# Seven-product gate projection in one FFN block, and a longer delay before the hidden tiles of two blocks are transposed

A Trainium2 kernel in Tile, reviewed for correctness before it was run.

## The reference

~~~python
import jax, jax.numpy as jnp
from jax import lax
import numpy as np
D_MODEL = 1024
BATCH = 1
SEQ = 256
DEPTH = 1
CHUNK = 64
Q_BLOCK = 128
FOX_HEAD_DIM = 128
N_FOX_HEADS = D_MODEL // FOX_HEAD_DIM
FOX_WIDTH = N_FOX_HEADS * FOX_HEAD_DIM
SGU_GROUP_DIM = 128
N_SGU_GROUPS = D_MODEL // SGU_GROUP_DIM
SGU_WIDTH = N_SGU_GROUPS * SGU_GROUP_DIM
SGU_LEN = 128
D_FF = 4 * D_MODEL
RMS_EPS = 1e-6
LN_EPS = 1e-5
COL_Q = 0
COL_K = COL_Q + FOX_WIDTH
COL_V = COL_K + FOX_WIDTH
COL_F = COL_V + FOX_WIDTH
COL_U = COL_F + N_FOX_HEADS
COL_SV = COL_U + SGU_WIDTH
COL_GA = COL_SV + SGU_WIDTH
COL_GB = COL_GA + D_MODEL
IN_WIDTH = COL_GB + D_MODEL
kernel_name = "fox_gmlp_gated_macaron_block"
def rmsnorm(x, g):
    xf = x.astype(jnp.float32)
    y = xf * lax.rsqrt(jnp.mean(xf * xf, axis=-1, keepdims=True) + RMS_EPS)
    return (y * g.astype(jnp.float32)).astype(x.dtype)
def swiglu(h, w_gate, w_up, w_down):
    return (jax.nn.silu(h @ w_gate) * (h @ w_up)) @ w_down
def forgetting_attention(q, k, v, f_logit, b_forget):
    B, S, H, D = q.shape
    nb = S // Q_BLOCK
    scale = 1.0 / np.sqrt(D).astype(np.float32)
    log_f = jax.nn.log_sigmoid(f_logit.astype(jnp.float32) + b_forget.astype(jnp.float32))
    c = jnp.cumsum(log_f, axis=1).transpose(0, 2, 1)
    kh = k.transpose(0, 2, 1, 3)
    vh = v.transpose(0, 2, 1, 3)
    qb = q.transpose(0, 2, 1, 3).reshape(B, H, nb, Q_BLOCK, D).transpose(2, 0, 1, 3, 4)
    cb = c.reshape(B, H, nb, Q_BLOCK).transpose(2, 0, 1, 3)
    k_pos = jnp.arange(S)
    def block(args):
        q_blk, c_blk, idx = args
        s = jnp.einsum('bhqd,bhkd->bhqk', q_blk, kh).astype(jnp.float32) * scale
        s = s + c_blk[..., :, None] - c[:, :, None, :]
        q_pos = idx * Q_BLOCK + jnp.arange(Q_BLOCK)
        s = jnp.where(k_pos[None, :] <= q_pos[:, None], s, -jnp.inf)
        p = jax.nn.softmax(s, axis=-1).astype(vh.dtype)
        return jnp.einsum('bhqk,bhkd->bhqd', p, vh)
    out = lax.map(block, (qb, cb, jnp.arange(nb)))
    return out.transpose(1, 0, 3, 2, 4).reshape(B, S, H * D)
def spatial_gating(u, v, ln_g, ln_b, w_s, b_s):
    B, S, W = v.shape
    G, C, L = N_SGU_GROUPS, SGU_GROUP_DIM, SGU_LEN
    vf = v.astype(jnp.float32).reshape(B, S, G, C)
    mu = jnp.mean(vf, axis=-1, keepdims=True)
    var = jnp.mean(jnp.square(vf - mu), axis=-1, keepdims=True)
    vn = ((vf - mu) * lax.rsqrt(var + LN_EPS)).reshape(B, S, W)
    vn = (vn * ln_g.astype(jnp.float32) + ln_b.astype(jnp.float32)).reshape(B, S // L, L, G, C)
    pos = jnp.arange(L)
    mask = (pos[None, :] // CHUNK) <= (pos[:, None] // CHUNK)
    w = jnp.where(mask[None], w_s.astype(jnp.float32), 0.0)
    mixed = jnp.einsum('gts,bnsgc->bntgc', w, vn) + b_s.astype(jnp.float32).T[None, None, :, :, None]
    return u * mixed.reshape(B, S, W).astype(u.dtype)
def setup_inputs(seed: int = 0) -> dict:
    key = jax.random.key(seed)
    ks = jax.random.split(key, 24)
    L, D, F = DEPTH, D_MODEL, D_FF
    nrm = lambda k, shape, fan_in: jax.random.normal(k, shape, jnp.float32) * (fan_in ** -0.5)
    gain = lambda k, shape: 1.0 + 0.05 * jax.random.normal(k, shape, jnp.float32)
    return {
        "x": jax.random.normal(ks[0], (BATCH, SEQ, D), jnp.float32),
        "ffn1_pre_g": gain(ks[1], (L, D)),
        "ffn1_w_gate": nrm(ks[2], (L, D, F), D),
        "ffn1_w_up": nrm(ks[3], (L, D, F), D),
        "ffn1_w_down": nrm(ks[4], (L, F, D), F),
        "ffn1_post_g": gain(ks[5], (L, D)),
        "mix_pre_g": gain(ks[6], (L, D)),
        "w_in": nrm(ks[7], (L, D, IN_WIDTH), D),
        "b_forget": jax.random.uniform(ks[8], (L, N_FOX_HEADS), jnp.float32, 2.0, 6.0),
        "sgu_ln_g": gain(ks[9], (L, SGU_WIDTH)),
        "sgu_ln_b": 0.02 * jax.random.normal(ks[10], (L, SGU_WIDTH), jnp.float32),
        "sgu_w_s": nrm(ks[11], (L, N_SGU_GROUPS, SGU_LEN, SGU_LEN), SGU_LEN),
        "sgu_b_s": 1.0 + 0.02 * jax.random.normal(ks[12], (L, N_SGU_GROUPS, SGU_LEN), jnp.float32),
        "w_out": nrm(ks[13], (L, D, D), D),
        "mix_post_g": gain(ks[14], (L, D)),
        "ffn2_pre_g": gain(ks[15], (L, D)),
        "ffn2_w_gate": nrm(ks[16], (L, D, F), D),
        "ffn2_w_up": nrm(ks[17], (L, D, F), D),
        "ffn2_w_down": nrm(ks[18], (L, F, D), F),
        "ffn2_post_g": gain(ks[19], (L, D)),
    }
def reference(x, ffn1_pre_g, ffn1_w_gate, ffn1_w_up, ffn1_w_down, ffn1_post_g,
              mix_pre_g, w_in, b_forget, sgu_ln_g, sgu_ln_b, sgu_w_s, sgu_b_s,
              w_out, mix_post_g, ffn2_pre_g, ffn2_w_gate, ffn2_w_up, ffn2_w_down,
              ffn2_post_g):
    B, S, D = x.shape
    H, HD = N_FOX_HEADS, FOX_HEAD_DIM
    for l in range(DEPTH):
        h = rmsnorm(x, ffn1_pre_g[l])
        x = x + 0.5 * rmsnorm(swiglu(h, ffn1_w_gate[l], ffn1_w_up[l], ffn1_w_down[l]), ffn1_post_g[l])
        h = rmsnorm(x, mix_pre_g[l])
        z = h @ w_in[l]
        q = z[..., COL_Q:COL_K].reshape(B, S, H, HD)
        k = z[..., COL_K:COL_V].reshape(B, S, H, HD)
        v = z[..., COL_V:COL_F].reshape(B, S, H, HD)
        f_logit = z[..., COL_F:COL_U]
        u_s = jax.nn.gelu(z[..., COL_U:COL_SV], approximate=False)
        v_s = jax.nn.gelu(z[..., COL_SV:COL_GA], approximate=False)
        gate_a = jax.nn.sigmoid(z[..., COL_GA:COL_GB])
        gate_b = jax.nn.sigmoid(z[..., COL_GB:IN_WIDTH])
        o_a = forgetting_attention(q, k, v, f_logit, b_forget[l])
        o_b = spatial_gating(u_s, v_s, sgu_ln_g[l], sgu_ln_b[l], sgu_w_s[l], sgu_b_s[l])
        merged = gate_a * o_a + gate_b * o_b
        x = x + rmsnorm(merged @ w_out[l], mix_post_g[l])
        h = rmsnorm(x, ffn2_pre_g[l])
        x = x + 0.5 * rmsnorm(swiglu(h, ffn2_w_gate[l], ffn2_w_up[l], ffn2_w_down[l]), ffn2_post_g[l])
    return x
_drawn_inputs = setup_inputs
def setup_inputs(seed=0):
    import zlib
    import numpy as np
    out = dict(_drawn_inputs(seed))
    spreads = {}
    factors = {'sgu_ln_g': 2.715, 'sgu_ln_b': 6.899, 'sgu_b_s': 5.957, 'ffn2_post_g': 3.609}
    for name, (base, spread) in spreads.items():
        noise = np.random.default_rng([zlib.crc32(name.encode()), seed]).standard_normal(out[name].shape)
        drawn = base * np.exp(spread * noise) if base else spread * noise
        out[name] = __import__('jax').numpy.asarray(drawn.astype(out[name].dtype))
    for name, factor in factors.items():
        out[name] = (out[name] * factor).astype(out[name].dtype)
    return out
~~~

## The kernel before

This version passed the check below.

~~~python
from contextlib import ExitStack
import numpy as np
import concourse.bass as bass
import concourse.tile as tile
from concourse import mybir
from concourse._compat import with_exitstack
F32 = mybir.dt.float32
F32R = mybir.dt.float32r
AF = mybir.ActivationFunctionType
ALU = mybir.AluOpType
AX = mybir.AxisListType
PSUM = bass.MemoryType.PSUM
P = 128
D = 1024
T = 256
NT = T // P
FF = 4096
NF = FF // P
KT = D // P
H = 8
HD = 128
RMS_EPS = 1e-6
LN_EPS = 1e-5
SCALE = 1.0 / float(np.sqrt(np.float32(HD)))
NB = 4
KEEP = 1
LAST = 3
HOLD = 2
WARM = 14
FORGET, SCORES, TURN = 5, 3, 3
FAST1 = {(b, "u") for b in range(1, NB)}
FAST2 = FAST1
FASTM = {"ga"}
@with_exitstack
def block(ctx: ExitStack, tc: tile.TileContext, a: dict, out: bass.AP):
    nc = tc.nc
    const = ctx.enter_context(tc.tile_pool(name="const", bufs=1))
    raws = ctx.enter_context(tc.tile_pool(name="raws", bufs=7))
    wts = ctx.enter_context(tc.tile_pool(name="wts", bufs=4))
    mid = ctx.enter_context(tc.tile_pool(name="mid", bufs=9))
    big = ctx.enter_context(tc.tile_pool(name="big", bufs=3))
    part = ctx.enter_context(tc.tile_pool(name="part", bufs=1))
    small = ctx.enter_context(tc.tile_pool(name="small", bufs=4))
    psum = ctx.enter_context(tc.tile_pool(name="psum", bufs=8, space=PSUM))
    def bank(name):
        return psum.tile([P, 512], F32, tag="ps", name=name)
    def mid_tile(shape, name):
        return mid.tile(shape, F32, tag="m", name=name)
    const.tile([P, 32], F32, name="pad0")
    x = const.tile([P, NT, D], F32, name="x")
    nc.sync.dma_start(out=x[:, 0, :], in_=a["x"][0])
    xT = const.tile([P, KT, NT, 2, P], F32R, name="xT")
    ident = const.tile([P, P], F32, name="ident")
    nc.sync.dma_start(out=ident, in_=a["ident"])
    power = const.tile([P, 4], F32, name="power")
    const.tile([P, 32], F32, name="pad1")
    nc.vector.memset(power, -0.5)
    def gain(*names, by=D):
        pair = raws.tile([P, 2048], F32, tag="raw", name=f"g_{names[0]}")
        gs = [pair[:, i * D:(i + 1) * D] for i in range(len(names))]
        for name, g in zip(names, gs):
            for c in range(0, D, by):
                nc.sync.dma_start(out=g[:, c:c + by], in_=a[name][:, c:c + by])
        return gs
    def split(hi, lo, src):
        return [nc.scalar.copy(out=hi, in_=src),
                nc.vector.tensor_tensor(out=lo, in0=src, in1=hi.bitcast(F32), op=ALU.subtract)]
    def in_order(instructions):
        last = {}
        for i in instructions:
            if i.ins.engine in last:
                tc.add_manual_dep(i.ins, last[i.ins.engine], mybir.DependencyInfo(
                    mybir.DependencyClass.NoSync, mybir.DependencyReason.DATA), reason="in_order")
            last[i.ins.engine] = i.ins.name
    def load(src, name, parts=1):
        raw = raws.tile([P, 2048], F32, tag="raw", name=f"raw_{name}")
        for c in range(0, 2048, 2048 // parts):
            cs = slice(c, c + 2048 // parts)
            nc.sync.dma_start(out=raw[:, cs], in_=src[:, cs])
        return raw
    def parts_of(raw, name, parts=1, trace=None):
        hi = wts.tile([P, 2048], F32R, tag="hi", name=f"hi_{name}")
        lo = wts.tile([P, 2048], F32R, tag="lo", name=f"lo_{name}")
        for c in range(0, 2048, 2048 // parts):
            cs = slice(c, c + 2048 // parts)
            done = split(hi[:, cs], lo[:, cs], raw[:, cs])
            if trace is not None:
                trace.append(done)
        return hi, lo
    def quarter(src, name, parts=1):
        return parts_of(load(src, name), name, parts)
    pending = []
    def later(n, fn):
        pending.append([n, fn])
    def tick():
        now = [e for e in pending if e[0] <= 1]
        pending[:] = [e for e in pending if e[0] > 1]
        for e in pending:
            e[0] -= 1
        for e in now:
            e[1]()
    def square_sum(srcs, name, trace=None, shared=True):
        ms = small.tile([P, 2], F32, tag="ms", name=f"ms_{name}")
        for c, src in enumerate(srcs):
            if shared and c == 1:
                junk = mid_tile([P, 512], f"junk_{name}{c}")
                done = nc.vector.scalar_tensor_tensor(out=junk, in0=src, scalar=1.0 / D, in1=src, op0=ALU.mult,
                                                      op1=ALU.mult, accum_out=ms[:, c:c + 1])
                if trace is not None:
                    trace.append(done)
                continue
            junk = small.tile([P, 512], mybir.dt.bfloat16, tag="junk", name=f"junk_{name}{c}", bufs=1)
            nc.scalar.activation(out=junk, in_=src, func=AF.Square, scale=1.0 / 32.0, accum_out=ms[:, c:c + 1])
        return ms
    def rstd(ms, name, trace=None):
        r = small.tile([P, 1], F32, tag="r", name=f"r_{name}")
        done = [nc.vector.tensor_scalar(out=r, in0=ms[:, 0:1], scalar1=ms[:, 1:2], scalar2=RMS_EPS, op0=ALU.add,
                                        op1=ALU.add),
                nc.gpsimd.tensor_tensor(out=r, in0=r, in1=power[:, 0:1], op=ALU.pow)]
        if trace is not None:
            trace.extend(done)
        return r
    def halves(v):
        return [v[:, c * 512:(c + 1) * 512] for c in range(2)]
    def to_xT(t, c, src, name):
        ps = bank(f"tp_{name}{t}{c}")
        for i in range(4):
            nc.tensor.transpose(out=ps[:, i * P:(i + 1) * P], in_=src[:, i * P:(i + 1) * P], identity=ident)
        dst = xT[:, c * 4:c * 4 + 4, t]
        return split(dst[:, :, 0, :], dst[:, :, 1, :], ps.rearrange("p (k c) -> p k c", c=P))
    def normed(t, c, r, g, name):
        hn = mid_tile([P, 512], f"hn_{name}{t}{c}")
        return hn, nc.vector.scalar_tensor_tensor(out=hn, in0=halves(x[:, t])[c], scalar=r, in1=g[c], op0=ALU.mult,
                                                  op1=ALU.mult)
    def pre_norm(t, g, name):
        r = rstd(square_sum(halves(x[:, t]), f"{name}{t}"), f"{name}{t}")
        hs = [normed(t, c, r, halves(g), name)[0] for c in range(2)]
        def go():
            for c in range(2):
                to_xT(t, c, hs[c], name)
        return go
    def post_norm(t, ys, g, half, name):
        ms = square_sum(ys, f"{name}{t}", shared=False)
        ygs = []
        for c in range(2):
            yg = mid_tile([P, 512], f"yg_{name}{t}{c}")
            nc.vector.scalar_tensor_tensor(out=yg, in0=ys[c], scalar=half, in1=halves(g)[c], op0=ALU.mult, op1=ALU.mult)
            ygs.append(yg)
        r = rstd(ms, f"{name}{t}")
        for xc, yg in zip(halves(x[:, t]), ygs):
            nc.vector.scalar_tensor_tensor(out=xc, in0=yg, scalar=r, in1=xc, op0=ALU.mult, op1=ALU.add)
    def wide(ps, lhs):
        top = ps.rearrange("p (t a c) -> p t a c", a=2, c=P)[:, :, 0, :]
        for k in range(KT):
            hi, lo = lhs(k)
            nc.tensor.matmul(ps, lhsT=hi, rhs=xT[:, k], start=k == 0, stop=False, skip_group_check=True)
            nc.tensor.matmul(top, lhsT=lo, rhs=xT[:, k, :, 0, :], start=False, stop=k == KT - 1, skip_group_check=True)
    def wide_sum(ps, name, scale=1.0):
        pv = ps.rearrange("p (t a c) -> p t a c", a=2, c=P)
        n = pv.shape[1]
        low = mid_tile([P, n, P], f"low_{name}")
        nc.scalar.activation(out=low, in_=pv[:, :, 1, :], func=AF.Copy, scale=scale)
        s = mid_tile([P, n, P], f"s_{name}")
        if scale == 1.0:
            nc.vector.tensor_tensor(out=s, in0=pv[:, :, 0, :], in1=low, op=ALU.add)
        else:
            nc.vector.scalar_tensor_tensor(out=s, in0=pv[:, :, 0, :], scalar=scale, in1=low, op0=ALU.mult, op1=ALU.add)
        return s
    def proj(ps, t, w, kh, i, n):
        for k in range(i * 4 // n, (i + 1) * 4 // n):
            hi, lo = [v[:, k * 512:(k + 1) * 512] for v in w]
            for q, (xs, v) in enumerate(((0, hi), (0, lo), (1, hi))):
                nc.tensor.matmul(ps, lhsT=xT[:, kh * 4 + k, t, xs, :], rhs=v, start=kh == 0 and k == 0 and q == 0,
                                 stop=kh == 1 and k == 3 and q == 2)
    def section(src, name, done, first=None, within=None):
        for c in range(2):
            pss = [bank(f"{name}{t}{c}") for t in range(NT)]
            for kh in range(2):
                early = first and (c, kh) == (0, 0)
                w = first[kh] if first and c == 0 else quarter(src[c, kh], f"{name}{c}{kh}")
                for i in range(2):
                    if early:
                        for j in range(2):
                            if (i, j) == (1, 1):
                                within()
                            proj(pss[i], i, w, kh, j, 2)
                    else:
                        for t in range(NT):
                            proj(pss[t], t, w, kh, i, 2)
                    if kh == 1 and i == 1:
                        for t in range(NT):
                            done(t, c, pss[t])
                    yield
    def section_by_tile(src, name, done, parts=1):
        ws = {}
        for t in range(NT):
            for c in range(2):
                for kh in range(2):
                    if (c, kh) not in ws:
                        ws[c, kh] = quarter(src[c, kh], f"{name}{c}{kh}", parts)
                ps = bank(f"{name}{t}{c}")
                for kh in range(2):
                    proj(ps, t, ws[c, kh], kh, 0, 1)
                    if kh == 1:
                        done(t, c, ps)
                    yield
    def sums(name):
        kept = big.tile([P, NT, 2, 512], F32, tag="b", name=f"kept_{name}")
        for t in range(NT):
            for c in range(2):
                hi, lo = [xT[:, c * 4:c * 4 + 4, t, i, :].bitcast(F32) for i in range(2)]
                nc.vector.tensor_tensor(out=kept[:, t, c].rearrange("p (k c) -> p k c", c=P), in0=hi, in1=lo, op=ALU.add)
        a11, a12, a21, a22 = [kept[:, i, j] for i in range(2) for j in range(2)]
        parts = part.tile([P, 4, 4, 2, P], F32R, tag="p", name=f"parts_{name}")
        v = []
        for i, (p, q, op) in enumerate(((a21, a22, ALU.subtract), (0, a11, ALU.subtract), (a11, a21, ALU.subtract),
                                        (a12, 1, ALU.add))):
            p, q = [v[z] if isinstance(z, int) else z for z in (p, q)]
            v.append(mid_tile([P, 512], f"sum_{name}{i}"))
            nc.vector.tensor_tensor(out=v[i], in0=p, in1=q, op=op)
            split(parts[:, i, :, 0, :], parts[:, i, :, 1, :], v[i].rearrange("p (k c) -> p k c", c=P))
        return parts
    def fast(src, name, parts, done, dma):
        def get(c, kh):
            return load(src[c, kh], f"{name}{c}{kh}")
        def lhs_x(kh, t):
            return lambda k, xs: xT[:, kh * 4 + k, t, xs, :]
        def lhs_s(i):
            return lambda k, xs: parts[0][:, i, k, xs, :]
        def product(ps, lhs, raw, nm, start):
            w = parts_of(raw, f"{name}{nm}")
            for k in range(4):
                hi, lo = [z[:, k * 512:(k + 1) * 512] for z in w]
                for q, (xs, z) in enumerate(((0, hi), (0, lo), (1, hi))):
                    nc.tensor.matmul(ps, lhsT=lhs(k, xs), rhs=z, start=start and k == 0 and q == 0,
                                     stop=k == 3 and q == 2, skip_group_check=True)
        def add(out, p, q):
            nc.vector.tensor_tensor(out=out, in0=p, in1=q, op=ALU.add)
        def mixed(nm, p, q, op):
            o = mid_tile([P, 512], f"{name}{nm}")
            nc.vector.tensor_tensor(out=o, in0=p, in1=q, op=op)
            return o
        def two(first, second):
            raw = get(*first)
            nc.gpsimd.dma_start(out=raw, in_=src[second], accum_op=ALU.add)
            return raw
        b11 = get(0, 0)
        a = bank(f"{name}A")
        product(a, lhs_x(0, 0), b11, "p1", True)
        p1 = mid_tile([P, 512], f"{name}p1")
        nc.scalar.copy(out=p1, in_=a)
        yield
        if dma:
            t1 = two((1, 0), (0, 0))
        else:
            b12 = get(1, 0)
            add(b11, b11, b12)
            t1 = b11
        c = bank(f"{name}C")
        product(c, lhs_s(0), t1, "p5", True)
        yield
        b22 = get(1, 1)
        add(b11, t1, b22)
        b = bank(f"{name}B")
        product(b, lhs_s(1), b11, "p6", True)
        u2 = mixed("u2", b, p1, ALU.add)
        w = mixed("w", c, u2, ALU.subtract)
        yield
        b21 = get(0, 1)
        product(a, lhs_x(1, 0), b21, "p2", False)
        done(0, 0, a)
        yield
        product(c, lhs_s(3), b22, "p3", False)
        add(b11, b11, b21)
        if not dma:
            add(b12, b12, b22)
        done(0, 1, mixed("y01", c, u2, ALU.subtract))
        yield
        d = bank(f"{name}D")
        product(d, lhs_s(2), two((1, 0), (1, 1)) if dma else b12, "p7", True)
        done(1, 1, mixed("y11", w, d, ALU.subtract))
        yield
        product(d, lhs_x(1, 1), b11, "p4", False)
        done(1, 0, mixed("y10", d, u2, ALU.add))
        yield
    marks = {}
    def ffn(n, quick, done, before=None, after=None, first=None, within=None):
        gs, us, dn = a[f"g{n}"], a[f"u{n}"], a[f"dn{n}"]
        hTs, ys, downs, sgs = {}, {}, {}, {}
        def down(f, t, cs=(0, 1)):
            if f not in downs:
                w = quarter(dn[f // 2], f"d{n}_{f}")
                for i in range(2):
                    downs[f + i] = [v[:, i * 1024:(i + 1) * 1024] for v in w]
            if t not in ys:
                ys[t] = [bank(f"y{n}_{t}{c}") for c in range(2)]
            hi, lo = downs[f]
            for q, (xs, w) in enumerate(((0, hi), (0, lo), (1, hi))):
                for c in cs:
                    nc.tensor.matmul(ys[t][c], lhsT=hTs[f // 4][:, f % 4, t, xs, :], rhs=w[:, c * 512:(c + 1) * 512],
                                     start=f == 0 and q == 0, stop=f == NF - 1 and q == 2)
        def gate_done(b):
            def go(t, c, y):
                sg = mid_tile([P, 512], f"sg{n}_{b}{t}{c}")
                nc.scalar.activation(out=sg, in_=y, func=AF.Silu)
                sgs[t, c] = sg
            return go
        def up_done(b):
            def go(t, c, y):
                h = sgs[t, c]
                nc.vector.tensor_tensor(out=h, in0=y, in1=h, op=ALU.mult)
                def turn():
                    f4 = 2 * b + c
                    if f4 not in hTs:
                        hTs[f4] = big.tile([P, 4, NT, 2, P], F32R, tag="b", name=f"hT{n}_{f4}")
                    ps = bank(f"hp{n}_{b}{t}{c}")
                    for i in range(4):
                        nc.tensor.transpose(out=ps[:, i * P:(i + 1) * P], in_=h[:, i * P:(i + 1) * P], identity=ident)
                    marks[n, f4] = split(hTs[f4][:, :, t, 0, :], hTs[f4][:, :, t, 1, :],
                                         ps.rearrange("p (i c) -> p i c", c=P))[1]
                later(2, turn)
            return go
        side, parts = [], []
        for b in range(NB):
            steps = []
            for src, kind, fn in ((gs[b], "g", gate_done(b)), (us[b], "u", up_done(b))):
                nm = f"{kind}{n}_{b}"
                if (b, kind) == (0, "g"):
                    steps.append((section(src, nm, fn, first, within) if first else section_by_tile(src, nm, fn, 4), 8))
                elif (b, kind) in quick:
                    steps.append((fast(src, nm, parts, fn, (b, "g") in quick), 7))
                else:
                    steps.append((section(src, nm, fn), 8))
            total = sum(k for _, k in steps)
            keep = HOLD if b == NB - 1 else 0
            had, gone, at = len(side) - keep, 0, 0
            for gen, _ in steps:
                for _ in gen:
                    at += 1
                    if b == 0 and at == 4 and before:
                        before()
                    if b == 0 and at == 9 and quick:
                        parts.append(sums(f"f{n}"))
                    tick()
                    while had > 0 and gone < had * at // total:
                        f = side.pop(0)
                        down(f, 0)
                        down(f, 1)
                        gone += 1
            side += range(8 * b, 8 * b + 8)
        for f in side[:HOLD]:
            down(f, 0)
            down(f, 1)
            tick()
        late = side[HOLD:]
        for f in late:
            down(f, 0)
        done(0, ys[0])
        keep = KEEP if after else LAST
        for f in late[:-keep]:
            down(f, 1)
        if after:
            after()
        for c in range(2):
            for f in late[-keep:]:
                down(f, 1, (c,))
        done(1, ys[1])
    def run(gen):
        for _ in gen:
            tick()
    def forget():
        mask = mid_tile([P, P], "mask")
        nc.sync.dma_start(out=mask, in_=a["mask"])
        wf = mid_tile([P, KT, H], "wf")
        nc.sync.dma_start(out=wf, in_=a["w_f"])
        bf = small.tile([H, 1], F32, tag="bf", name="bf", bufs=1)
        nc.sync.dma_start(out=bf, in_=a["b_forget"])
        wfs = raws.tile([P, 2 * KT, P], F32R, tag="raw", name="wfs")[:, 0:KT]
        idr = const.tile([P, 2, P], F32R, name="idr")
        zero = const.tile([P, 1], F32, name="zero")
        pick = const.tile([P, H], F32R, name="pick")
        cs = small.tile([P, 3, P], F32R, tag="cs", name="cs", bufs=1)
        nc.vector.memset(zero, 0.0)
        with tc.issue_after(marks[1, 6].ins):
            nc.vector.tensor_copy(out=wfs, in_=zero.unsqueeze(2).broadcast_to([P, KT, P]))
            split(wfs[:, :, 0:H], wfs[:, :, 32:32 + H], wf)
            nc.vector.tensor_copy(out=idr[:, 0], in_=ident)
            nc.vector.tensor_copy(out=idr[:, 1], in_=mask)
            nc.vector.tensor_tensor(out=pick, in0=ident[:, 0:H], in1=ident[:, 32:32 + H], op=ALU.add)
            nc.vector.tensor_copy(out=cs, in_=zero.unsqueeze(2).broadcast_to([P, 3, P]))
        later(FORGET, lambda: forget_gates(wfs, bf, zero, cs))
        return cs, idr, pick
    def forget_gates(wfs, bf, zero, cs):
        fps = bank("fps")
        for k in range(KT):
            nc.tensor.matmul(fps, lhsT=wfs[:, k, :], rhs=xT[:, k], start=k == 0, stop=k == KT - 1)
        fv = fps.rearrange("p (t a c) -> p t a c", t=NT, a=2)
        fl = mid_tile([H, NT, P], "fl")
        fa = mid_tile([H, NT, P], "fa")
        nc.scalar.activation(out=fa, in_=fv[0:H, :, 1], func=AF.Identity, bias=bf)
        nc.vector.tensor_tensor(out=fl, in0=fv[0:H, :, 0], in1=fa, op=ALU.add)
        for part in range(2):
            fa = mid_tile([H, NT, P], f"fa{part}")
            nc.scalar.copy(out=fa, in_=fv[32:32 + H, :, part])
            nc.vector.tensor_tensor(out=fl, in0=fl, in1=fa, op=ALU.add)
        fa = mid_tile([H, NT, P], "fabs")
        nc.vector.scalar_tensor_tensor(out=fa, in0=fl, scalar=-1.0, in1=fl, op0=ALU.mult, op1=ALU.max)
        nc.scalar.activation(out=fa, in_=fa, func=AF.Exp, scale=-1.0)
        nc.scalar.activation(out=fa, in_=fa, func=AF.Ln, bias=1.0)
        nc.vector.tensor_scalar(out=fl, in0=fl, scalar1=-1.0, scalar2=0.0, op0=ALU.mult, op1=ALU.max)
        nc.vector.tensor_tensor(out=fl, in0=fl, in1=fa, op=ALU.add)
        cc = mid_tile([H, NT, P], "cc")
        fl, cf = [v.rearrange("p t c -> p (t c)") for v in (fl, cc)]
        nc.vector.tensor_tensor_scan(out=cf, data0=fl, data1=zero[0:H].broadcast_to([H, NT * P]), initial=0.0,
                                     op0=ALU.add, op1=ALU.add)
        nc.scalar.copy(out=cs[0:H, 0:2], in_=cc)
        nc.vector.tensor_tensor(out=cs[32:32 + H, 0:2], in0=cc, in1=cs[0:H, 0:2].bitcast(F32), op=ALU.subtract)
        nc.vector.tensor_copy(out=cs[:, 2], in_=cs[:, 0].bitcast(F32))
    def attention(v, cs, idr, pick, between):
        oA = big.tile([P, NT, D], F32, tag="b", name="oA")
        for h in range(H):
            if h == 5:
                between()
            w = quarter(a["w_qk"][h // 2, h % 2], f"qk{h}")
            qk = []
            for m in range(2):
                ps = bank(f"qk{h}{m}")
                hl = [z[:, m * 1024:(m + 1) * 1024].rearrange("p (k n) -> p k n", k=KT) for z in w]
                wide(ps, lambda k: [z[:, k, :] for z in hl])
                qk.append(wide_sum(ps, f"qk{h}{m}", SCALE if m == 0 else 1.0))
                if m == 1:
                    later(SCORES, lambda h=h, qk=qk: scores(h, qk, v, oA, cs, idr, pick))
                tick()
        return oA
    def scores(h, qk, v, oA, cs, idr, pick):
        q, k = qk
        S = bank(f"S{h}")
        sts = [S[:, 0:128], S[:, 128:384]]
        nc.tensor.matmul(S[:, 0:384], lhsT=pick[:, h:h + 1].broadcast_to([P, P]), rhs=cs, start=True, stop=False,
                         skip_group_check=True)
        nc.tensor.matmul(S[:, 0:256], lhsT=idr[:, 0, :], rhs=idr[:, 1:2, :].broadcast_to([P, 2, P]), start=False,
                         stop=False, skip_group_check=True)
        nc.tensor.matmul(sts[0], lhsT=q[:, 0, :], rhs=k[:, 0, :], start=False, stop=True, skip_group_check=True)
        nc.tensor.matmul(S[:, 128:256], lhsT=q[:, 1, :], rhs=k[:, 1, :], start=False, stop=True, skip_group_check=True)
        nc.tensor.matmul(S[:, 256:384], lhsT=q[:, 1, :], rhs=k[:, 0, :], start=False, stop=True, skip_group_check=True)
        nmx = small.tile([P, NT], F32, tag="nmx", name=f"nmx{h}")
        sm = small.tile([P, NT], F32, tag="sm", name=f"sm{h}")
        pr = mid_tile([P, 384], f"p{h}")
        for t in range(NT):
            nc.vector.tensor_reduce(out=nmx[:, t:t + 1], in_=sts[t], axis=AX.X, op=ALU.max, negate=True)
            nc.scalar.activation(out=pr[:, t * P:t * P + (t + 1) * P], in_=sts[t], func=AF.Exp,
                                 bias=nmx[:, t:t + 1], accum_out=sm[:, t:t + 1])
        rs = small.tile([P, NT], F32, tag="rs", name=f"rs{h}")
        nc.vector.reciprocal(out=rs, in_=sm)
        hc = slice(h * P, (h + 1) * P)
        def turn():
            tp = bank(f"pT{h}")
            for j in range(3):
                js = slice(j * P, (j + 1) * P)
                nc.tensor.transpose(out=tp[:, js], in_=pr[:, js], identity=ident)
            pT = mid_tile([P, 3, P], f"pT{h}")
            nc.scalar.copy(out=pT, in_=tp[:, 0:384].rearrange("p (j c) -> p j c", c=P))
            later(1 if h < 6 else 2, lambda: values(pT))
        def values(pT):
            O = bank(f"O{h}")
            nc.tensor.matmul(O[:, 0:P], lhsT=pT[:, 0, :], rhs=v[:, 0, hc], start=True, stop=True, skip_group_check=True)
            nc.tensor.matmul(O[:, P:2 * P], lhsT=pT[:, 1, :], rhs=v[:, 1, hc], start=True, stop=False, skip_group_check=True)
            nc.tensor.matmul(O[:, P:2 * P], lhsT=pT[:, 2, :], rhs=v[:, 0, hc], start=False, stop=True, skip_group_check=True)
            for t in range(NT):
                nc.vector.tensor_scalar_mul(oA[:, t, hc], O[:, t * P:(t + 1) * P], rs[:, t:t + 1])
        later(TURN, turn)
    def mixer(turn_in):
        v = big.tile([P, NT, D], F32, tag="b", name="v")
        def v_done(t, c, ps):
            nc.scalar.copy(out=v[:, t, c * 512:(c + 1) * 512], in_=ps)
        later(4, turn_in[1])
        kept = forget()
        run(section_by_tile(a["w_v"], "v", v_done, 4))
        parts = []
        def columns(src, name, done):
            run(fast(src, name, parts, done, True) if name in FASTM else section(src, name, done))
        oA = attention(v, *kept, between=lambda: parts.append(sums("mx")))
        def ga_done(t, c, ps):
            oc = oA[:, t, c * 512:(c + 1) * 512]
            sg = mid_tile([P, 512], f"sga{t}{c}")
            nc.scalar.activation(out=sg, in_=ps, func=AF.Sigmoid)
            later(5, lambda: nc.vector.tensor_tensor(out=oc, in0=oc, in1=sg, op=ALU.mult))
        columns(a["w_ga"], "ga", ga_done)
        ws = raws.tile([P, 2 * H, P], F32, tag="raw", name="ws")[:, 0:H]
        nc.vector.memset(ws[64:128, :, 0:64], 0.0)
        nc.sync.dma_start(out=ws[0:64], in_=a["w_s"][0:64])
        nc.sync.dma_start(out=ws[64:128, :, 64:128], in_=a["w_s"][64:128, :, 64:128])
        bs = const.tile([P, H], F32, name="bs")
        nc.sync.dma_start(out=bs, in_=a["b_s"])
        lng, lnb = gain("sgu_ln_g", "sgu_ln_b")
        vn = big.tile([P, NT, D], F32, tag="b", name="vn")
        def sv_done(t, c, ps):
            g = vn[:, t, c * 512:(c + 1) * 512]
            nc.scalar.activation(out=g, in_=ps, func=AF.Gelu)
            st = small.tile([P, 4, 6], F32, tag="st", name=f"st{t}{c}")
            mv = small.tile([P, 4, 2], F32, tag="mv", name=f"mv{t}{c}")
            for i in range(4):
                nc.vector.bn_stats(out=st[:, i, :], in_=g[:, i * P:(i + 1) * P])
                nc.vector.bn_aggr(out=mv[:, i, :], in_=st[:, i, :])
            rl = small.tile([P, 4], F32, tag="rl", name=f"rl{t}{c}")
            nc.vector.tensor_scalar_add(rl, mv[:, :, 1], LN_EPS)
            nc.gpsimd.tensor_tensor(out=rl, in0=rl, in1=power, op=ALU.pow)
            for i in range(4):
                gi = g[:, i * P:(i + 1) * P]
                cc = slice(c * 512 + i * P, c * 512 + (i + 1) * P)
                nc.vector.scalar_tensor_tensor(out=gi, in0=gi, scalar=mv[:, i, 0:1], in1=lng[:, cc],
                                               op0=ALU.subtract, op1=ALU.mult)
                nc.vector.scalar_tensor_tensor(out=gi, in0=gi, scalar=rl[:, i:i + 1], in1=lnb[:, cc],
                                               op0=ALU.mult, op1=ALU.add)
        columns(a["w_sv"], "sv", sv_done)
        u = big.tile([P, NT, D], F32, tag="b", name="u")
        def u_done(t, c, ps):
            nc.scalar.activation(out=u[:, t, c * 512:(c + 1) * 512], in_=ps, func=AF.Gelu)
            def mix():
                mx = bank(f"mx{t}{c}")
                for i in range(4):
                    g = c * 4 + i
                    nc.tensor.matmul(mx[:, i * P:(i + 1) * P], lhsT=ws[:, g, :], rhs=vn[:, t, g * P:(g + 1) * P],
                                     start=True, stop=True)
                for i in range(4):
                    g = c * 4 + i
                    gc = slice(g * P, (g + 1) * P)
                    nc.vector.scalar_tensor_tensor(out=u[:, t, gc], in0=mx[:, i * P:(i + 1) * P], scalar=bs[:, g:g + 1],
                                                   in1=u[:, t, gc], op0=ALU.add, op1=ALU.mult)
            later(2 + t, mix)
        columns(a["w_u"], "u", u_done)
        ms = {}
        def turn_m(t):
            for c in range(2):
                to_xT(t, c, ms[t, c], "m")
        def gb_done(t, c, ps):
            cs = slice(c * 512, (c + 1) * 512)
            sg = mid_tile([P, 512], f"sgb{t}{c}")
            nc.scalar.activation(out=sg, in_=ps, func=AF.Sigmoid)
            nc.vector.tensor_tensor(out=sg, in0=u[:, t, cs], in1=sg, op=ALU.mult)
            nc.vector.tensor_tensor(out=sg, in0=oA[:, t, cs], in1=sg, op=ALU.add)
            ms[t, c] = sg
            if (t, c) == (1, 0):
                turn_m(0)
        run(section_by_tile(a["w_gb"], "gb", gb_done))
        gp, gn = gain("mix_post_g", "ffn2_pre_g")
        ys, turn = {}, {}
        def wo_done(t, c, ps):
            ys[t, c] = ps
            if (t, c) == (0, 0):
                turn_m(1)
            if c == 1:
                post_norm(t, [ys[t, 0], ys[t, 1]], gp, 1.0, "pm")
                turn[t] = pre_norm(t, gn, "f2")
                if t == 0:
                    later(4, turn[0])
        run(section_by_tile(a["w_o"], "wo", wo_done))
        return turn
    idle = mid.tile([P, 512], mybir.dt.bfloat16, tag="m", name="idle")
    nc.vector.memset(idle, 0.0)
    warm = bank("warm")
    for _ in range(WARM):
        nc.tensor.matmul(warm, lhsT=idle[:, 0:P], rhs=idle, start=True, stop=True)
    g = halves(gain("ffn1_pre_g", by=512)[0])
    nc.sync.dma_start(out=x[:, 1, :], in_=a["x"][1])
    trace, splits, hn = [], [], {}
    def norm_of(t, c):
        hn[t, c], i = normed(t, c, rs[t], g, "f1")
        trace.append(i)
    def turn_of(t, c):
        trace.extend(to_xT(t, c, hn[t, c], "f1"))
    rs = []
    for t in range(NT):
        rs.append(rstd(square_sum(halves(x[:, t]), f"f1{t}", trace), f"f1{t}", trace))
        norm_of(t, 0)
    first = [parts_of(load(a["g1"][0][0, c], f"g1_0{c}", 4), f"g1_0{c}", 4, splits) for c in range(2)]
    turn_of(0, 0)
    trace.extend(splits[0])
    turn_of(1, 0)
    for i in splits[1:4]:
        trace.extend(i)
    norm_of(0, 1)
    norm_of(1, 1)
    def within():
        turn_of(0, 1)
        trace.extend(splits[4])
        turn_of(1, 1)
        for i in splits[5:]:
            trace.extend(i)
        in_order(trace)
    turn, gs = {}, []
    def done1(t, y):
        if not gs:
            gs.extend(gain("ffn1_post_g", "mix_pre_g"))
        post_norm(t, y, gs[0], 0.5, "p1")
        turn[t] = pre_norm(t, gs[1], "mx")
    ffn(1, FAST1, done1, after=lambda: turn[0](), first=first, within=within)
    turn = mixer(turn)
    g2 = []
    def done2(t, y):
        if not g2:
            g2.extend(gain("ffn2_post_g"))
        post_norm(t, y, g2[0], 0.5, "p2")
        for c in range(2):
            nc.sync.dma_start(out=out[t, :, c * 512:(c + 1) * 512], in_=x[:, t, c * 512:(c + 1) * 512])
    ffn(2, FAST2, done2, before=lambda: turn[1]())
def _dn(w):
    return np.ascontiguousarray(w.reshape(NF // 2, 2, P, D).transpose(0, 2, 1, 3)).reshape(NF // 2, P, 2048)
def _sec(w):
    w = w.reshape(2, 4, P, 2, 512)
    return np.ascontiguousarray(w.transpose(3, 0, 2, 1, 4)).reshape(2, 2, P, 2048)
def _blocks(w):
    return np.stack([_sec(w[:, b * 1024:(b + 1) * 1024]) for b in range(NB)])
def _qk(q, k):
    w = np.stack([q, k]).reshape(2, KT, P, H, HD)
    return np.ascontiguousarray(w.transpose(3, 2, 0, 1, 4)).reshape(H // 2, 2, P, 2048)
def kernel(**inputs):
    import concourse.bacc as bacc
    from concourse.bass_utils import run_bass_kernel_spmd
    i = {k: np.asarray(v) for k, v in inputs.items()}
    w = i["w_in"][0]
    d = D
    cols = {"q": 0, "k": d, "v": 2 * d, "f": 3 * d, "u": 3 * d + H, "sv": 4 * d + H, "ga": 5 * d + H, "gb": 6 * d + H}
    sec = {n: w[:, c:c + (H if n == "f" else d)] for n, c in cols.items()}
    mask = np.where(np.tril(np.ones((P, P), bool)), 0.0, -3e38).astype(np.float32)
    arrays = {
        "x": np.ascontiguousarray(i["x"].reshape(NT, P, D)),
        "ident": np.eye(P, dtype=np.float32),
        "mask": mask,
        "g1": _blocks(i["ffn1_w_gate"][0]),
        "u1": _blocks(i["ffn1_w_up"][0]),
        "dn1": _dn(i["ffn1_w_down"][0]),
        "g2": _blocks(i["ffn2_w_gate"][0]),
        "u2": _blocks(i["ffn2_w_up"][0]),
        "dn2": _dn(i["ffn2_w_down"][0]),
        "w_qk": _qk(sec["q"], sec["k"]),
        "w_f": np.ascontiguousarray(sec["f"].reshape(KT, P, H).transpose(1, 0, 2)),
        "w_o": _sec(i["w_out"][0]),
        "w_s": np.ascontiguousarray(i["sgu_w_s"][0].transpose(2, 0, 1)),
        "b_s": np.ascontiguousarray(i["sgu_b_s"][0].T),
        "b_forget": np.ascontiguousarray(i["b_forget"].reshape(H, 1)),
    }
    for n in ("v", "u", "sv", "ga", "gb"):
        arrays[f"w_{n}"] = _sec(sec[n])
    for n in ("ffn1_pre_g", "ffn1_post_g", "mix_pre_g", "mix_post_g", "ffn2_pre_g", "ffn2_post_g", "sgu_ln_g",
              "sgu_ln_b"):
        arrays[n] = np.ascontiguousarray(np.broadcast_to(i[n].reshape(1, D), (P, D)))
    nc = bacc.Bacc("TRN2", target_bir_lowering=False, num_devices=1)
    feeds, aps = {}, {}
    for n, v in arrays.items():
        feeds[f"in_{n}"] = v
        aps[n] = nc.dram_tensor(f"in_{n}", v.shape, mybir.dt.from_np(v.dtype), kind="ExternalInput").ap()
    out = nc.dram_tensor("out_0", (NT, P, D), F32, kind="ExternalOutput").ap()
    with tile.TileContext(nc) as tc:
        block(tc, aps, out)
    r = run_bass_kernel_spmd(nc, [feeds], core_ids=[0])
    return r.results[0]["out_0"].reshape(1, T, D)
~~~

## The change

The change moves the gate projection of FFN block 2 onto the Strassen-like `fast` path, so that block forms both gate and up from seven products each. Because `(2, "g")` is now in `quick`, both calls also form some of their weight sums with accumulating DMAs instead of vector adds. The transposes of the hidden activations in blocks 1 and 2 are queued four steps after the up result instead of two. This gives the vector engine time to finish the product before TensorE reaches the transposes, and it applies to both FFNs.

~~~diff
--- before.py
+++ after.py
@@ -27,9 +27,9 @@
 LAST = 3
 HOLD = 2
 WARM = 14
 FORGET, SCORES, TURN = 5, 3, 3
-FAST1 = {(b, "u") for b in range(1, NB)}
+FAST1 = {(b, "u") for b in range(1, NB)} | {(2, "g")}
 FAST2 = FAST1
 FASTM = {"ga"}
 @with_exitstack
 def block(ctx: ExitStack, tc: tile.TileContext, a: dict, out: bass.AP):
@@ -286,8 +286,9 @@
     marks = {}
     def ffn(n, quick, done, before=None, after=None, first=None, within=None):
         gs, us, dn = a[f"g{n}"], a[f"u{n}"], a[f"dn{n}"]
         hTs, ys, downs, sgs = {}, {}, {}, {}
+        early = [b for b in range(NB - 1) if (b, "u") in quick]
         def down(f, t, cs=(0, 1)):
             if f not in downs:
                 w = quarter(dn[f // 2], f"d{n}_{f}")
                 for i in range(2):
@@ -317,9 +318,9 @@
                     for i in range(4):
                         nc.tensor.transpose(out=ps[:, i * P:(i + 1) * P], in_=h[:, i * P:(i + 1) * P], identity=ident)
                     marks[n, f4] = split(hTs[f4][:, :, t, 0, :], hTs[f4][:, :, t, 1, :],
                                          ps.rearrange("p (i c) -> p i c", c=P))[1]
-                later(2, turn)
+                later(4 if b in early else 2, turn)
             return go
         side, parts = [], []
         for b in range(NB):
             steps = []
~~~

## The check

The check is the build for the chip, then a run in the instruction-level simulator with its race detector on. The run must end, and the outputs must be finite and agree with the reference within bounds. The ways it can end:

A. it passes
B. a data race: two accesses to the same memory (SBUF, PSUM or DRAM) that nothing orders, a PSUM bank conflict among them
C. a semaphore race: a wait that different increments can meet, or an increment or clear that is not ordered with a wait and can change what the wait sees
D. deadlock or hang: instructions wait on each other for ever, whether the build finds the cycle, the simulator stops, or the run times out
E. NaN or inf turns up in an output or on the way
F. wrong values: finite, but they differ from the reference by more than the check allows
G. a read of memory that was never written or still holds another tile's data, or an access out of bounds
H. the build refuses the kernel: no space, an operand or instruction that the hardware rules do not allow, or a check of the builder such as low-precision accumulation
I. the chip stops the program with an error

## The review, before the run

**`hTs`: the order of `turn` against `down` (least trust).** `turn` writes `hTs[f4][:, :, t]`, and `down(f, t)` reads `hTs[f // 4][:, f % 4, t, xs, :]`. Dependencies follow the order in which the code issues instructions. A read issued before its write therefore gets no edge from that write; the write merely waits for the read.

`later(n)` called in step s fires at the tick after step s+n-1. `fast` calls `done` for (0,0), (0,1), (1,1), (1,0) in its steps 4 to 7. Block 1 has 8+7 = 15 steps, so these are at = 12 to 15. With `later(4 if b in early else 2, turn)` and `early == [1, 2]`, the turns fire as follows:
- (0,0): block 1, at = 15; creates `hTs[2]`, writes t=0.
- (0,1): block 2, at = 1; creates `hTs[3]`, writes t=0.
- (1,1): block 2, at = 2; writes `hTs[3]` t=1.
- (1,0): block 2, at = 3; writes `hTs[2]` t=1.

Block 2 starts with side = 8..15, so had = 8, and total = 7+7 = 14. The drain test is `gone < had * at // total`. At at = 1, 8//14 = 0. At at = 2, 16//14 = 1, so f = 8 is popped and both `down(8, 0)` and `down(8, 1)` are issued. `down(8, 1)` reads `hTs[2][:, 0, 1, ...]`, which is written only at the tick of at = 3.

The dictionary key exists, so Python raises nothing. The six matmuls read the t=1 part of a tile of which only t=0 is written. The `big` slots have carried `kept_f1`, `hT1_0` and `hT1_1`, so those bytes most likely still belong to an earlier tile. If not, they were never written.

With the old delay of 2, (1,0) fired at at = 1 of block 2, before the first drain. The old total of 15 would also drain at at = 2, so the delay alone causes the fault. Block 2 into block 3 is safe: had = 8-2 = 6, total = 15, the first drain is at at = 3 (18//15 = 1), and `tick()` runs before the drain loop. Block 0 keeps delay 2 and is safe.

**`mid`, 9 slots.** In `fast` up, four `sg` tiles plus at most three of p1, u2, w and the y tiles make 7. In block 2's gate, three leftover `h` tiles plus p1 make 4, and the leftovers are gone by at = 3. The new `sg` tiles start at step 4. No slot cycle.

**`big`, 3 slots.** `hT1_2` arrives with only `hT1_1` live. `hT1_4` arrives with `hT1_3` live. At block 3's end tiles 5, 6 and 7 make exactly 3. Safe.

**PSUM, 8 banks.** Four `y` banks stay open. `fast` holds at most A, C and B together, and a transpose bank joins only before B is taken or after B has been read. The peak is 7. Each accumulator begins with `start=True` on its own bank, and the second product in A, C and D is added with `start=False`.

**`raws`, 7 slots, and `wts`, 4 slots.** `fast` holds at most four raws (b11, b12, b22 and b21, when `dma` is False), and a `down` quarter adds one. Weight pairs number about two. Safe.

**DMA accumulation.** `two` loads through sync, then accumulates through `nc.gpsimd.dma_start(..., accum_op=ALU.add)` into the same tile, so the two are ordered. The Trainium skill's "DMA: Bandwidth & Descriptors" allows accumulation only from GpSimd, which is the engine used. `ga` already ran this path.

**Formulas and numerics.** t1 = b11+b12, then b11 becomes t1+b22, then b21 is added; both modes agree. `parts` is built at at = 9 of block 0, long before block 2, from an unchanged `xT`. The extra rounding is the kind already accepted for `ga` and up.

**Step counts.** `fast` yields 7 times and is listed as 7. `gate_done` fills `sgs[t, c]` for all four tiles before up reads them. `marks[1, 6]` comes from block 3 with its delay unchanged.

The first failure should be the simulator refusing the stale or unwritten read in `down(8, 1)` of FFN 1.

A 3%, B 3%, C 1%, D 2%, E 5%, F 3%, G 80%, H 2%, I 1%.

Forecast: G.

## The result

The version read memory that it had not written, or went out of bounds.

~~~text
RuntimeError: Attempt to read data for sbuf tensor hT1_2_879 (id: 112) accessed memory that's potentially conflicting with
  - kept_f1_331 (line 208, id: 43)
~~~

## The repair

A later version passed the same check. Against the failing version:

~~~diff
--- before.py
+++ after.py
@@ -319,7 +319,7 @@
                         nc.tensor.transpose(out=ps[:, i * P:(i + 1) * P], in_=h[:, i * P:(i + 1) * P], identity=ident)
                     marks[n, f4] = split(hTs[f4][:, :, t, 0, :], hTs[f4][:, :, t, 1, :],
                                          ps.rearrange("p (i c) -> p i c", c=P))[1]
-                later(4 if b in early else 2, turn)
+                later(3 if b in early else 2, turn)
             return go
         side, parts = [], []
         for b in range(NB):
@@ -343,7 +343,7 @@
                     if b == 0 and at == 9 and quick:
                         parts.append(sums(f"f{n}"))
                     tick()
-                    while had > 0 and gone < had * at // total:
+                    while had > 0 and gone < had * max(0, at - 2) // (total - 2):
                         f = side.pop(0)
                         down(f, 0)
                         down(f, 1)
~~~

## Which parts matter

Each of these was run through the same check:

- only the part of the repair at lines 322 to 322 (from `later(4 if b in early else 2, turn)`) of the failing version: passed the check
- only the part of the repair at lines 346 to 346 (from `while had > 0 and gone < had * at // total:`) of the failing version: passed the check

## Why

**The fault.** Two counters must agree: the delay after which `turn` writes a hidden tile, and the step at which the side queue starts to issue `down` on it. The line `later(4 if b in early else 2, turn)` moved the first. The test `gone < had * at // total` left the second where it was.

A call queued with delay n in step s, before that step's `tick()`, runs in the `tick()` of step s+n-1. Block 1 of FFN 1 has 8 gate steps and 7 up steps. In `fast`, `done` is called in its steps 4 to 7, in the order (0,0), (0,1), (1,1), (1,0), so at block 1's `at` = 12 to 15. With delay 4 the first turn runs at `at` = 15. It creates `hTs[2]` and writes its t=0 half. The turn for (1,0), which writes the t=1 half of `hTs[2]`, is queued in step 15 and runs three steps later, at `at` = 3 of block 2.

In block 2 `had` is 8 and `total` is 7+7 = 14. At `at` = 1 the quotient 8//14 is 0. At `at` = 2, 16//14 is 1, so f = 8 is popped and `down(8, 0)` and `down(8, 1)` are issued. `down(8, 1)` reads `hTs[2][:, 0, 1, ...]` one step before the code issues its write. A dependency follows the order of issue, so the read gets no edge from that write.

The tile already has its slot through the t=0 write. `big` has three slots, taken in turn by `kept_f1`, `hT1_0` and `hT1_1`, and by the tool's message `hT1_2` came into the slot of `kept_f1`. The unwritten half still belongs to `kept_f1`, and the tool names exactly that pair: `hT1_2_879` against `kept_f1_331`.

**The repair.** Both changed lines bear on the fault, and the part runs show that either one alone is enough.
- Line 322, delay 3: the (1,0) turn now runs at `at` = 2 of block 2. `tick()` stands before the drain loop, so the write is issued just before `down(8, 1)` in the same step. There is no step to spare.
- Line 346, `had * max(0, at - 2) // (total - 2)`: in block 2 the first pop moves to `at` = 4, since 8//12 = 0 at `at` = 3 and 16//12 = 1 at `at` = 4. The delay-4 write at `at` = 3 then comes first. At `at` = total the expression still reaches `had`, so the whole queue is drained.

Together they put the write at `at` = 2 and the first read at `at` = 4. Both cure the fault, because the write precedes the read in issue order and the dependency is then tracked. Neither merely quiets the check.

**What has nothing to do with it.** The added `(2, "g")` in `FAST1`, with its accumulating DMAs, stays in the repaired version and in both part runs, all of which passed. With the old total of 15 the first pop would also fall at `at` = 2 (16//15 = 1), so delay 4 should fail without the gate change as well (not run). Blocks 2 to 3 were safe even with delay 4: the last turn ran at `at` = 3, and the first pop was at `at` = 3 (18//15 = 1), after `tick()`.

**Not settled.** The message names the tile but neither the instruction nor the half. That it is `down(8, 1)` follows from the count, and f = 8 is the only index popped before the write. FFN 2 uses the same set and the same counts and should fail likewise; the run did not get that far.

## On a chip

Yes: by the code, the write of the t=1 half is issued after the read, so TensorE would multiply old `kept_f1` bytes in place of hidden values and the second token tile would come out wrong, with finite numbers. The Trainium skill's overview page says that the engines are ordered only by semaphores, and nothing shown suggests that the chip would notice a stale SBUF read; this was not run on a chip.

## The review in hindsight

The review forecast G and named the read that the tool's message fits. The deciding step was to turn both schedules into one count of steps: "(1,0): block 2, at = 3; writes `hTs[2]` t=1" against "At at = 2, 16//14 = 1, so f = 8 is popped". It also noted that the dictionary key already exists, so Python would not object, and that dependencies follow issue order. That is why the result is a stale read and neither a build error nor a data race.

It foresaw that the bytes "most likely still belong to an earlier tile" and listed `kept_f1` among the candidates. Slots used in turn would have pointed to that name: three slots, with `kept_f1`, `hT1_0` and `hT1_1` taking them first, so `hT1_2` would return to the first.

Its statement that the delay alone is to blame agrees with the part runs, since the fast gate stayed in and passed. No real flaw shows in the part that decided the forecast.

## What to carry to other kernels

When a change lengthens the delay of a deferred write, find every reader that a separate counter schedules, and work out both step numbers across the block boundary, including whether the deferred calls run before or after the reads within a step. A tile that is written in parts can already have its slot while one part still holds an earlier tile's bytes, so check each part's write against each part's read. Automatic dependency tracking makes a read wait for writes that the code issued before it; a write issued later waits for the read instead.
